# A change to a kernel

A Trainium2 kernel in raw Bass for eight cores. Each change is traced through the code before it is run; then its result is given, and at the end why.

## The inputs

From the reference program:

~~~python
D_MODEL = 1024
BATCH = 8
SEQ = 2048
DEPTH = 1
DEC_BATCH = 128
DEC_SEQ = 1
PAST_LEN = 16384
PAGE_SIZE = 128
D_CONV = D_MODEL
CONV_WIDTH = 31
D_POOL = D_MODEL
POOL_WINDOWS = (2, 4, 8, 16)
POOL_GROUPS = len(POOL_WINDOWS)
POOL_GW = D_POOL // POOL_GROUPS
POOL_MAX = 16
D_FF = ((8 * D_MODEL // 3 + 127) // 128) * 128
N_MOD = 9
D_IN = 2 * D_CONV + D_POOL + 2 * D_MODEL
DN_ALPHA = (2.0 * DEPTH) ** 0.25
DN_BETA = (8.0 * DEPTH) ** -0.25
FFN_RES = 0.5
LN_EPS = 1e-5
kernel_name = "gated_conv_pool_macaron_decoder_step"
def setup_inputs(seed: int = 0) -> dict:
    key = jax.random.key(seed)
    ks = jax.random.split(key, 32)
    f32 = jnp.float32
    def nrm(k, shape, scale):
        return jax.random.normal(k, shape, f32) * scale
    def gain(k, shape):
        return 1.0 + 0.05 * jax.random.normal(k, shape, f32)
    L = DEPTH
    return {
        "x_prompt": nrm(ks[0], (BATCH, SEQ, D_MODEL), 1.0),
        "x_sample": nrm(ks[1], (DEC_BATCH, DEC_SEQ, D_MODEL), 1.0),
        "state_conv": nrm(ks[2], (L, DEC_BATCH, CONV_WIDTH - 1, D_CONV), 0.5),
        "state_pool": nrm(ks[3], (L, DEC_BATCH, POOL_MAX - 1, D_POOL), 1.0),
        "c_prompt": nrm(ks[4], (BATCH, D_MODEL), 1.0),
        "c_sample": nrm(ks[5], (DEC_BATCH, D_MODEL), 1.0),
        "w_ada": nrm(ks[6], (L, D_MODEL, N_MOD * D_MODEL), 0.5 * D_MODEL ** -0.5),
        "b_ada": nrm(ks[7], (L, N_MOD * D_MODEL), 0.01),
        "ffn1_w_in": nrm(ks[8], (L, D_MODEL, 2 * D_FF), D_MODEL ** -0.5),
        "ffn1_w_out": nrm(ks[9], (L, D_FF, D_MODEL), DN_BETA * D_FF ** -0.5),
        "ln1_g": gain(ks[10], (L, D_MODEL)),
        "ln1_b": nrm(ks[11], (L, D_MODEL), 0.02),
        "w_in": nrm(ks[12], (L, D_MODEL, D_IN), D_MODEL ** -0.5),
        "conv_w": nrm(ks[13], (L, CONV_WIDTH, D_CONV), CONV_WIDTH ** -0.5),
        "conv_b": nrm(ks[14], (L, D_CONV), 0.02),
        "conv_ln_g": gain(ks[15], (L, D_CONV)),
        "conv_ln_b": nrm(ks[16], (L, D_CONV), 0.02),
        "w_conv_out": nrm(ks[17], (L, D_CONV, D_MODEL), D_CONV ** -0.5),
        "pool_w": nrm(ks[18], (L, POOL_GROUPS, POOL_GW, POOL_GW), POOL_GW ** -0.5),
        "pool_scale": 1.0 + 0.1 * jax.random.normal(ks[19], (L, D_POOL), f32),
        "w_pool_out": nrm(ks[20], (L, D_POOL, D_MODEL), D_POOL ** -0.5),
        "w_out": nrm(ks[21], (L, D_MODEL, D_MODEL), DN_BETA * D_MODEL ** -0.5),
        "ln2_g": gain(ks[22], (L, D_MODEL)),
        "ln2_b": nrm(ks[23], (L, D_MODEL), 0.02),
        "ffn2_w_in": nrm(ks[24], (L, D_MODEL, 2 * D_FF), D_MODEL ** -0.5),
        "ffn2_w_out": nrm(ks[25], (L, D_FF, D_MODEL), DN_BETA * D_FF ** -0.5),
        "ln3_g": gain(ks[26], (L, D_MODEL)),
        "ln3_b": nrm(ks[27], (L, D_MODEL), 0.02),
    }
~~~

## The kernel

This version passes the check below. Parts that the changes do not touch are left out, as marked.

~~~python
import numpy as np
from contextlib import ExitStack
import concourse.bass as bass
import concourse.mybir as mybir
from concourse.bass_utils import run_bass_kernel_spmd
F32 = mybir.dt.float32
BF16 = mybir.dt.bfloat16
AF = mybir.ActivationFunctionType
ALU = mybir.AluOpType
AX = mybir.AxisListType
D = 1024
KC = 8
DFF = 2816
FC = 22
NP = 1024
SW = 16
EPS = 1e-5
ALPHA = 2.0 ** 0.25
EPS_DN = EPS / (ALPHA * ALPHA)
POOL_W = (2, 4, 8, 16)
NSLOT = 4
SLOT = 4096
NQ = 4
NM = 256
NG = 32
ND = 9
GHAL = 8
UH = 6
UR = UH + NM
NTOEP = 7
FO = 4352
PV = {n: i for i, n in enumerate(
    ["ln1_g", "ln1_b", "ln2_g", "ln2_b", "ln3_g", "ln3_b", "conv_b", "cln_g", "cln_b", "pscale"])}
class Grp:
    def __init__(self, name, w, nb):
        self.name = name
        self.W = w
        self.NB = nb
        self.tiles = [(c, nb) for c in range(0, w, nb)]
        self.nt = len(self.tiles)
        self.s = w > NP
GA = Grp("a", 1044, 348)
GB = Grp("b", 1024, 512)
class Op:
    __slots__ = ("eng", "fn", "deps", "marked", "count", "dma_sem", "dma_val")
    def __init__(self, eng, fn, deps):
        self.eng = eng
        self.fn = fn
        self.deps = deps
        self.marked = False
        self.count = 0
        self.dma_sem = None
        self.dma_val = 0
def rect(x):
    if isinstance(x, tuple):
        return x
    es = 2 if x.dtype == BF16 else 4
    dims = x.ap
    row = dims[0][0]
    p0, f0 = divmod(x.offset, row)
    hi = f0 + 1
    for st, n in dims[1:]:
        hi += st * (n - 1)
    return (x.tensor.name, p0, p0 + dims[0][1], f0 * es, hi * es)
class Sched:
    ENGS = ("pe", "act", "dve", "pool", "sp")
    def __init__(self):
        self.ops = {e: [] for e in self.ENGS}
        self.rec = {}
        self.dma_counts = {}
        self.all_ops = []
    def add(self, eng, fn, reads=(), writes=(), dma_sem=None, n_dma=0):
        deps = []
        seen = set()
        op = Op(eng, fn, deps)
        def push(o):
            if id(o) not in seen:
                seen.add(id(o))
                deps.append(o)
        rr = [rect(x) for x in reads]
        ww = [rect(x) for x in writes]
        for n, p0, p1, b0, b1 in rr:
            for r in self.rec.get(n, ()):
                if r[5] and r[0] < p1 and p0 < r[1] and r[2] < b1 and b0 < r[3]:
                    push(r[4])
        for n, p0, p1, b0, b1 in ww:
            keep = []
            for r in self.rec.get(n, ()):
                if r[0] < p1 and p0 < r[1] and r[2] < b1 and b0 < r[3]:
                    push(r[4])
                    if p0 <= r[0] and r[1] <= p1 and b0 <= r[2] and r[3] <= b1:
                        continue
                keep.append(r)
            self.rec[n] = keep
        if dma_sem is not None:
            c = self.dma_counts.get(dma_sem, 0) + 16 * n_dma
            self.dma_counts[dma_sem] = c
            op.dma_sem = dma_sem
            op.dma_val = c
        for n, p0, p1, b0, b1 in rr:
            lst = self.rec.setdefault(n, [])
            if dma_sem is None:
                lst[:] = [r for r in lst if r[5] or r[4].eng != eng or r[4].dma_sem is not None
                          or (r[0], r[1], r[2], r[3]) != (p0, p1, b0, b1)]
            lst.append((p0, p1, b0, b1, op, False))
        for n, p0, p1, b0, b1 in ww:
            self.rec.setdefault(n, []).append((p0, p1, b0, b1, op, True))
        self.ops[eng].append(op)
        self.all_ops.append(op)
        return op
    def finalize(self):
        for op in self.all_ops:
            for d in op.deps:
                if d.dma_sem is None:
                    if d.eng == "pe" and op.eng == "pe":
                        continue
                    d.marked = True
        for e in self.ENGS:
            c = 0
            for op in self.ops[e]:
                if op.marked:
                    c += 1
                    op.count = c
    def emit(self, eng, handle, prog_sems, dma_sems):
        waited = {}
        for op in self.ops[eng]:
            need = {}
            for d in op.deps:
                if d.dma_sem is not None:
                    key, val, sem = ("dma", d.dma_sem), d.dma_val, dma_sems[d.dma_sem]
                else:
                    if d.eng == "pe" and eng == "pe":
                        continue
                    key, val, sem = ("eng", d.eng), d.count, prog_sems[d.eng]
                if waited.get(key, 0) < val:
                    waited[key] = val
                    need[key] = (sem, val)
            for sem, val in need.values():
                handle.wait_ge(sem, val)
            ins = op.fn(handle)
            if op.marked:
                ins.then_inc(prog_sems[eng], 1)
class Background:
    def __init__(self):
        self.gens = []
    def add(self, g):
        self.gens.append(g)
    def step(self, n=1):
        for _ in range(n):
            while self.gens:
                try:
                    next(self.gens[0])
                    break
                except StopIteration:
                    self.gens.pop(0)
    def drain(self):
        while self.gens:
            self.step()
def build_program():
    nc = bass.Bass("TRN2", target_bir_lowering=False)
    S = Sched()
    bg = Background()
    def din(name, shape):
        return nc.dram_tensor(name, list(shape), F32, kind="ExternalInput").ap()
    def dout(name, shape):
        return nc.dram_tensor(name, list(shape), F32, kind="ExternalOutput").ap()
    def dscr(name, shape, dt):
        return nc.dram_tensor(name, list(shape), dt, kind="Internal").ap()
    x_d = {"a": din("x_a", [KC, 128, GA.W]), "b": din("x_b", [KC, 128, GB.W])}
    sconv = din("sconv", [SW, 30, D])
    spool = din("spool", [SW, 15, D])
    sconvT = din("sconvT", [KC, 128, SW * 30])
    spoolT = din("spoolT", [KC, 128, SW * 15])
    c_all = din("c_all", [128, KC * 17])
    w_ada = din("w_ada", [18, 128, SLOT])
    ba_d = din("b_ada", [128, 72])
    pv_d = din("pvec", [128, 80])
    ffn_in_w = [din("ffn1_w_in", [11, 128, SLOT]), din("ffn2_w_in", [11, 128, SLOT])]
    ffn_out_w = [din("ffn1_w_out", [KC, 128, FC * 128]), din("ffn2_w_out", [KC, 128, FC * 128])]
    w_in = din("w_in", [10, 128, SLOT])
    w_co = din("w_conv_out", [2, 128, SLOT])
    w_po = din("w_pool_out", [2, 128, SLOT])
    w_o = din("w_out", [2, 128, SLOT])
    pool_w = din("pool_w", [128, 2048])
    cws_d = din("conv_ws", [128, KC * 31])
    cwv_d = din("conv_wv", [128, NG * 36])
    cpv_d = din("conv_pv", [128, 3 * NG])
    mask_d = din("mask", [128, 128])
    bo_d = din("bones", [128, 128])
    invc_d = din("invc", [128, 64])
    y_d = {"a": dout("y_a", [KC, 128, NP + SW]), "b": dout("y_b", [KC, 128, NP])}
    ncp_d = dout("ncp", [128, KC * 32])
    npp_d = dout("npp", [128, KC * NQ * UH])
    gls_d = dout("gls_o", [128, KC * SW])
    ups_d = dout("ups_o", [128, KC * SW])
    ncs_d = dout("ncs", [SW, 29, D])
    nps_d = dout("nps", [SW, 14, D])
    xr_d = {(n, i): dscr("xr%d%s" % (i, n), [KC, 128, g.W], F32)
            for n, g in (("a", GA), ("b", GB)) for i in (1, 2)}
    wp_dr = dscr("wp_dr", [2, 128, SLOT], BF16)
    tp_dr = dscr("tp_dr", [NG, 128, 36 * 32], BF16)
    es = ExitStack()
    with es:
        def sb(name, shape, dt=F32):
            return es.enter_context(nc.sbuf_tensor(name, list(shape), dt))
        ones_bf = sb("ones_bf", [128, 128], BF16)
        bones = sb("bones_sb", [128, 128], BF16)
        mask = sb("mask_sb", [128, 32, 4], BF16)
        cwv = sb("cwv", [128, NG, 36], BF16)
        cpv = sb("cpv", [128, 3, NG])
        pT = sb("pT", [128, 80])
        baT = sb("baT", [128, 72])
        cws = sb("cws", [128, KC, 31])
        modT = sb("modT", [128, 72, 17])
        cin = sb("cin", [128, KC, 17])
        cT = sb("cT", [128, KC, 17], BF16)
        invc = sb("invc_sb", [128, 4, 4, 4])
        epsT = sb("epsT", [128, 2])
        h_t = {"a": sb("hA", [128, KC, GA.W], BF16), "b": sb("hB", [128, KC, GB.W], BF16)}
        VB = sb("VB", [128, KC * GA.W])
        VS = sb("VS", [128, NG * (GHAL + NM)], BF16)
        ring = sb("ring", [128, NSLOT, SLOT], BF16)
        scr = [sb("scr0", [128, GA.W]), sb("scr1", [128, GA.W])]
        XS = sb("XS", [128, 3, GA.W])
        mean_sb = sb("mean_sb", [128, GA.W])
        rstd_sb = sb("rstd_sb", [128, GA.W])
        R = sb("R", [128, 22976], BF16)
        poolw = sb("poolw", [128, 4, 2, 256], BF16)
        ghalo = sb("ghalo", [128, NG, GHAL], BF16)
        uhalo = sb("uhalo", [128, KC, NQ, UH])
        gls = sb("gls", [128, KC, SW])
        ups = sb("ups", [128, KC, SW])
        ctx = sb("ctx", [128, KC, SW])
        mpv = sb("mpv", [128, KC, SW])
        csb = sb("csb", [128, KC, SW])
        sbf = sb("sbf", [128, KC, 2, SW], BF16)
        ncp_sb = sb("ncp_sb", [128, KC, NQ, 8])
        ts = sb("ts", [128, 6, SW])
        ps = es.enter_context(nc.psum_tensor("ps", [128, 8, 512], F32))
        def hid(g, j):
            return R[:, j * g.W:(j + 1) * g.W]
        pool3 = R[:, 0:8352]
        UPQ = R[:, 8352:8352 + 12576].bitcast(F32).rearrange("p (b q n) -> p b q n", b=6, q=NQ)
        glst = R[:, 20928:22976].rearrange("p (s n) -> p s n", s=2)
        scb = R[:, 20928:21952].rearrange("p (t a n) -> p t a n", t=2, a=2)
        slst = R[:, 18848:22944].rearrange("p (s g n) -> p s g n", s=4, g=4)
        GP = VS[:, :].rearrange("p (g n) -> p g n", n=GHAL + NM)
        tst = VS[:, 0:7 * 1152].rearrange("p (s n) -> p s n", n=1152)
        conv = VB[:, 0:8192].rearrange("p (g n) -> p g n", n=NM)
        sqc = [scr[i // 2][:, (i % 2) * 512:(i % 2) * 512 + 512] for i in range(4)]
        xs_bf = XS[:, :, :].rearrange("p s n -> p (s n)").bitcast(BF16)
        toep = [xs_bf[:, i * 1152:(i + 1) * 1152] for i in range(5)] + [
            poolw[:, :, :, :].rearrange("p a b n -> p (a b n)")[:, 0:1152], cwv[:, :, :].rearrange("p g n -> p (g n)")]
        def chunk(base, g, c):
            return base[:, c * g.W:(c + 1) * g.W]
        SEMS = {}
        def dma(eng, sem, pairs, reads, writes, **kw):
            SEMS.setdefault(sem, None)
            def fn(e):
                ins = None
                for (dst, src) in pairs:
                    ins = e.dma_start(out=dst, in_=src, **kw)
                    ins.then_inc(SEMS[sem], 16)
                return ins
            return S.add(eng, fn, reads=reads, writes=writes, dma_sem=sem, n_dma=len(pairs))
        def dk(name, i):
            return (name, 0, 1, i, i + 1)
        def aps(*xs):
            return [x for x in xs if not isinstance(x, (int, float))]
        def act(out, in_, func, bias=0.0, scale=1.0):
            S.add("act", lambda e: e.activation(out=out, in_=in_, func=func, bias=bias, scale=scale),
                  reads=[in_] + aps(bias, scale), writes=[out])
        def tt(out, in0, in1, op, eng="dve"):
            S.add(eng, lambda e: e.tensor_tensor(out=out, in0=in0, in1=in1, op=op), reads=[in0, in1], writes=[out])
        def stt(out, in0, scalar, in1, op0, op1):
            S.add("dve", lambda e: e.scalar_tensor_tensor(out=out, in0=in0, scalar=scalar, in1=in1, op0=op0, op1=op1),
                  reads=[in0, in1] + aps(scalar), writes=[out])
        def tsc(out, in0, s1, s2, op0, op1):
            S.add("dve", lambda e: e.tensor_scalar(out=out, in0=in0, scalar1=s1, scalar2=s2, op0=op0, op1=op1),
                  reads=[in0] + aps(s1, s2), writes=[out])
        def cpy(out, in_, eng="dve"):
            S.add(eng, lambda e: e.tensor_copy(out=out, in_=in_), reads=[in_], writes=[out])
        def mset(out, v, eng="dve"):
            S.add(eng, lambda e: e.memset(out, v), writes=[out])
        def pb(b, g):
            return ps[:, 3 * b:3 * b + g.nt, 0:g.NB]
        def pbs(b):
            return ps[:, 3 * b + 2, 328:344]
        def P3(ap, g):
            return ap.rearrange("p (t n) -> p t n", n=g.NB)
        def mm(outs, lhs, rhs, nk, order=None, mid=None):
            order = list(range(nk)) if order is None else list(order)
            for i, k in enumerate(order):
                lt, rt = lhs(k), rhs(k)
                if mid is not None and i == nk // 2:
                    mid()
                def fn(e, i=i, lt=lt, rt=rt):
                    ins = None
                    for o, c0, n in outs:
                        ins = e.matmul(o, lt, rt[:, c0:c0 + n], start=(i == 0), stop=(i == nk - 1))
                    return ins
                S.add("pe", fn, reads=[lt] + [rt[:, c0:c0 + n] for _, c0, n in outs], writes=[o for o, _, _ in outs])
        def bank(b, g):
            return [(ps[:, 3 * b + i, 0:n], c0, n) for i, (c0, n) in enumerate(g.tiles)]
        rctr = [0]
        def wblock(src, n=SLOT, key=()):
            s = rctr[0] % NSLOT
            rctr[0] += 1
            m = (n // 256) * 128
            for h, (a, z) in enumerate(((0, m), (m, n))):
                dst = ring[:, s, a:z]
                dma("pool", "w%d%d" % (s, h), [(dst, src[:, a:z])], list(key), [dst], max_dma_last_dim=8192)
            return s
        def sl(s, kn, cw):
            return ring[:, s, 0:kn * cw].rearrange("p (k n) -> p k n", n=cw)
        def modp(m, c):
            return modT[:, m * 8 + c, 0:1]
        def mods(m, c):
            return modT[:, m * 8 + c, 1:17]
        def pv(name, c):
            i = PV[name] * 8 + c
            return pT[:, i:i + 1]
        class Feed:
            def __init__(self, g, src, name, order, c0=0, n=None, slots=None, sem="xi"):
                n = g.W if n is None else n
                self.args = (g, src, name, order, c0, n, sem)
                self.slots = [XS[:, i, 0:n] for i in range(3)] if slots is None else slots
                self.at = 0
                self.got = {}
            def load(self):
                g, src, name, order, c0, n, sem = self.args
                if self.at < len(order):
                    i = self.at % len(self.slots)
                    oc = order[self.at]
                    ap = self.slots[i]
                    dma("sp", sem + str(i), [(ap, src[oc][:, c0:c0 + n])], [dk(name, oc)], [ap])
                    self.got[oc] = ap
                    self.at += 1
            def fill(self):
                while self.at < len(self.slots):
                    self.load()
        gate_f = {2: 0.5 / ALPHA, 5: 0.5 / ALPHA, 8: 0.5 / ALPHA}
        def ada_block(i):
            s = wblock(w_ada[i])
            bank = 6 + (i % 2)
            v = sl(s, KC, 512)
            def fn(e):
                ins = None
                for m in range(4):
                    for k in range(KC):
                        ins = e.matmul(ps[:, bank, m * 17:(m + 1) * 17], v[:, k, m * 128:(m + 1) * 128], cT[:, k, :],
                                       start=(k == 0), stop=(k == KC - 1))
                return ins
            S.add("pe", fn, reads=[ring[:, s, :], cT[:, :, :]], writes=[ps[:, bank, 0:68]])
            pieces = [(2 * i, 2, 0), (8 + 2 * i, 2, 34)] if i < 4 else [(4 * i, 4, 0)]
            for idx, n, o in pieces:
                src = ps[:, bank, o:o + n * 17].rearrange("p (m t) -> p m t", t=17)
                dst = modT[:, idx:idx + n, :]
                bb = baT[:, idx:idx + n].unsqueeze(2).to_broadcast([128, n, 17])
                m = idx // 8
                if m in (1, 4, 7):
                    stt(dst, src, 1.0, bb, ALU.add, ALU.add)
                elif m in gate_f:
                    stt(dst, src, gate_f[m], bb, ALU.mult, ALU.add)
                else:
                    tt(dst, src, bb, ALU.add)
        def h_main(g, c, src, mb, eng):
            hh = h_t[g.name]
            if eng == "dve":
                tsc(hh[:, c, 0:NP], src[:, 0:NP], modp(mb + 1, c), modp(mb, c), ALU.mult, ALU.add)
            else:
                act(hh[:, c, 0:NP], src[:, 0:NP], AF.Identity, bias=modp(mb, c), scale=modp(mb + 1, c))
        def h_samp(g, c, src, mb):
            if g.s:
                hh = h_t[g.name]
                t = ts[:, 4 + c % 2, :]
                tt(t, src[:, NP:NP + SW], mods(mb + 1, c), ALU.mult)
                tt(hh[:, c, NP:NP + SW], t, mods(mb, c), ALU.add)
        def setup():
            dma("sp", "s_c", [(cin[:, :, :], c_all.rearrange("p (c t) -> p c t", t=17))], [], [cin[:, :, :]])
            dma("sp", "s_p", [(baT[:, :], ba_d[:, :]), (pT[:, :], pv_d[:, :])], [], [baT[:, :], pT[:, :]])
            for i in range(4):
                o = VB[:, 2 * i * GA.W:(2 * i + 2) * GA.W].rearrange("p (c n) -> p c n", c=2)
                dma("sp", "s_x%d" % i, [(o, x_d["a"][2 * i:2 * i + 2].rearrange("c p n -> p c n"))], [], [o])
            mset(ones_bf[:, :], 1.0 / D)
            mset(epsT[:, 0:1], EPS)
            mset(epsT[:, 1:2], EPS_DN)
            mset(h_t["a"][:, :, NP + SW:GA.W], 0.0)
            act(cT[:, :, :], cin[:, :, :], AF.Silu)
            for m, f in gate_f.items():
                b = baT[:, m * 8:(m + 1) * 8]
                S.add("dve", lambda e, b=b, f=f: e.tensor_scalar_mul(out=b, in0=b, scalar1=f), reads=[b], writes=[b])
            for i in range(4):
                ada_block(i)
                for c in (2 * i, 2 * i + 1):
                    h_main(GA, c, chunk(VB, GA, c), 0, "dve")
                    h_samp(GA, c, chunk(VB, GA, c), 0)
        def consts_early():
            dma("pool", "s_w", [(mask[:, :, :], mask_d.rearrange("p (c q) -> p c q", q=4)),
                                (cwv[:, :, :], cwv_d.rearrange("p (g n) -> p g n", n=36))],
                [], [mask[:, :, :], cwv[:, :, :]])
            dma("sp", "s_k", [(cws[:, :, :], cws_d.rearrange("p (c k) -> p c k", k=31)),
                              (cpv[:, :, :], cpv_d.rearrange("p (r g) -> p r g", g=NG)),
                              (invc[:, :, :, :], invc_d.rearrange("p (g q m) -> p g q m", g=4, q=4))],
                [], [cws[:, :, :], cpv[:, :, :], invc[:, :, :, :]])
        def consts_late():
            dma("pool", "s_v", [(bones[:, :], bo_d[:, :])], [], [bones[:, :]])
        def build_toep(gi):
            o = tst[:, gi % 7, :]
            tt(o.rearrange("p (d c q) -> p d c q", d=ND, q=4), mask[:, :, :].unsqueeze(1).to_broadcast([128, ND, 32, 4]),
               cwv[:, gi, :].rearrange("p (d q) -> p d q", q=4).unsqueeze(2).to_broadcast([128, ND, 32, 4]), ALU.mult)
            dma("sp", "tw%d" % (gi % 7), [(tp_dr[gi], o)], [o], [dk("tp_dr", gi)])
        def gen_h0b():
            f = Feed(GB, x_d["b"], "x_b", list(range(KC)), slots=[XS[:, 0, 0:GB.W], XS[:, 1, 0:GB.W]])
            f.fill()
            for c in range(KC):
                h_main(GB, c, f.got[c], 0, "act")
                f.load()
                yield
        def sample_loads(src, n):
            o = VS[:, 0:2 * KC * n].bitcast(F32).rearrange("p (c n) -> p c n", n=n)
            dma("sp", "sx%d" % n, [(o, src.rearrange("c p n -> p c n"))], [], [o])
            return o
        def sample_conv_state(buf, c):
            a3 = buf[:, c, :].rearrange("p (s k) -> p s k", k=30)
            w = cws[:, c, 0:30].unsqueeze(1).to_broadcast([128, SW, 30])
            tt(a3, a3, w, ALU.mult)
            o = ctx[:, c, :]
            S.add("dve", lambda e: e.tensor_reduce(out=o, in_=a3, axis=AX.X, op=ALU.add), reads=[a3], writes=[o])
            b = pv("conv_b", c)
            S.add("dve", lambda e: e.tensor_scalar_add(out=o, in0=o, scalar1=b), reads=[o, b], writes=[o])
        def sample_pool_state(buf, c):
            w = POOL_W[c // 2]
            a3 = buf[:, c, :].rearrange("p (s k) -> p s k", k=15)[:, :, 16 - w:15]
            o = mpv[:, c, :]
            S.add("dve", lambda e: e.tensor_reduce(out=o, in_=a3, axis=AX.X, op=ALU.add), reads=[a3], writes=[o])
            if w > 2:
                S.add("dve", lambda e: e.tensor_scalar_mul(out=o, in0=o, scalar1=1.0 / w), reads=[o], writes=[o])
        def fold_loads():
            o = VS[:, FO:FO + SLOT].bitcast(F32)
            dma("sp", "s_pw", [(o, pool_w[:, :])], [], [o])
        def fold_scale():
            o = VS[:, FO:FO + SLOT].bitcast(F32)
            for i in range(8):
                f = 0.5 if i < 2 else 1.0
                tsc(poolw[:, i // 2, i % 2, :], o[:, i * 256:(i + 1) * 256], pv("pscale", i), f, ALU.mult, ALU.mult)
        def fold_src(half):
            o = 0 if half else FO
            return VS[:, o:o + SLOT]
        def fold_weight(half):
            dma("pool", "s_wp%d" % half, [(fold_src(half), w_po[half])], [], [fold_src(half)], max_dma_last_dim=8192)
# ... lines 452 to 457 left out
            def fn(e):
                ins = None
                for j in range(2):
                    ins = e.matmul(bk, poolw[:, gi, j, ic * 128:(ic + 1) * 128], wsrc[:, 2 * gi + j, :], start=(j == 0), stop=(j == 1))
                return ins
# ... lines 463 to 465 left out
        def shift_state():
            dma("sp", "sshift", [(ncs_d[:, :, :], sconv[:, 1:30, :]), (nps_d[:, :, :], spool[:, 1:15, :])], [], [])
# ... lines 468 to 481 left out
        def lnsum(g, i, r0, n):
            hh = h_t[g.name]
            return hh[:, 2 + 2 * i:4 + 2 * i, :].rearrange("p c n -> p (c n)").bitcast(F32)[:, r0:r0 + n]
# ... lines 485 to 509 left out
            def later():
                if first:
                    held_first[0] = (v, sq)
                    return
                for i, a in ((0, v), (1, sq)):
                    acc = lnsum(g, i, r0, n)
                    src = held_first[0][i] if held_first[0] is not None else acc
                    dst = hh[:, i, r0:r0 + n] if last else acc
                    tt(dst, src, a, ALU.add)
                held_first[0] = None
# ... lines 520 to 524 left out
        def flush_sums():
            while pend:
                pend.pop(0)()
        def ffn_out(g, f, gm, get, hook, mid=None):
            for oc in range(KC):
                s = wblock(ffn_out_w[f][oc], FC * 128)
                v = sl(s, FC, 128)
                b = oc % 2
                mm(bank(b, g), lambda k, v=v: v[:, k, :], lambda k: hid(g, k), FC, mid=mid and (lambda: mid(oc)))
                resid(g, pb(b, g), pbs(b), oc, gm, get(oc))
                hook(oc)
        def feeder(feed):
            def get(oc):
                ap = feed.got[oc]
                if oc > 0:
                    feed.load()
                return ap
            return get
        def ln_stats(g, c0, n):
            hh = h_t[g.name]
            a, b = hh[:, 0, c0:c0 + n], hh[:, 1, c0:c0 + n]
            p6, p7 = ps[:, 6, 0:n], ps[:, 7, 0:n]
            def st(e):
                e.matmul(p6, ones_bf[:, :], a, start=True, stop=True)
                return e.matmul(p7, ones_bf[:, :], b, start=True, stop=True)
            S.add("pe", st, reads=[a, b, ones_bf[:, :]], writes=[p6, p7])
            finish_stats(p6, p7, mean_sb[:, c0:c0 + n], rstd_sb[:, c0:c0 + n])
        def finish_stats(p6, p7, ms, rs_):
            act(ms, p6, AF.Copy)
            act(rs_, p6, AF.Square)
            tt(rs_, p7, rs_, ALU.subtract)
        def rstd_of(rs_, i):
            act(rs_, rs_, AF.Ln, bias=epsT[:, i:i + 1])
            act(rs_, rs_, AF.Exp, scale=-0.5)
# ... lines 559 to 591 left out
        def pieces(b, g, c0, c1):
            out = []
            while c0 < c1:
                t, o = divmod(c0, g.NB)
                n = min(c1 - c0, g.NB - o)
                out.append((ps[:, 3 * b + t, o:o + n], c0, n))
                c0 += n
            return out
        UORD = (6, 0, 4, 2, 7, 1, 5, 3)
        def wpk(h):
            return ("wp_dr", 0, 1, 8 * h, 8 * h + 8)
        def mixer(g, x1name, x1src):
# ... lines 604 to 606 left out
            def pooled(c):
                return pool3[:, c * g.W:(c + 1) * g.W]
            def siluln(c):
                return chunk(VS, g, c)
            def merged(c):
                return pool3[:, c * g.W:(c + 1) * g.W]
            mset(GP[:, :, 0:GHAL], 0.0) if first else cpy(GP[:, :, 0:GHAL], ghalo[:, :, :])
            def glu_move(c):
                st = glst[:, c % 2, :]
                pairs = [(GP[:, 4 * c + i, GHAL:], st[32 * i:32 * i + 32, :].rearrange("c (q m) -> c q m", q=NQ)) for i in range(4)]
                dma("sp", "gr%d" % (c % 2), pairs, [st], [GP[:, 4 * c:4 * c + 4, GHAL:]])
            def tload(gi):
                if gi < NG:
                    o = toep[gi % NTOEP]
                    dma("sp", "tl%d" % (gi % NTOEP), [(o, tp_dr[gi])], [dk("tp_dr", gi)], [o])
# ... lines 622 to 653 left out
                def cmm(e):
                    ins = None
                    for t in range(2):
                        gi = 2 * u + t
                        for d in range(ND):
                            ins = e.matmul(ps[:, bk, t * NM:(t + 1) * NM], toep[gi % NTOEP][:, d * 128:(d + 1) * 128],
                                           GP[:, gi, GHAL - d:GHAL - d + NM], start=(d == 0), stop=(d == ND - 1))
                    return ins
# ... lines 662 to 682 left out
            for i, c in enumerate(UORD):
# ... lines 684 to 690 left out
                U, P, Q = UPQ[:, 3 * b], UPQ[:, 3 * b + 1], UPQ[:, 3 * b + 2]
# ... lines 692 to 736 left out
            def gate_mm(oc, s):
                v = sl(s, KC, 512)
                cc = oc % 4
                mm(bank(0, g), lambda k: v[:, k, cc * 128:(cc + 1) * 128], hrhs, KC)
                act(P3(scr[oc % 2][:, 0:g.W], g), pb(0, g), AF.Tanh, scale=0.5)
            def conv_stats(e):
                ins = None
                for t in range(2):
                    ins = e.matmul(ps[:, 6, :], bones[:, :], scb[:, t].rearrange("p a n -> p (a n)"), start=(t == 0), stop=(t == 1))
                return ins
            ms, rsd = mean_sb[:, 512:512 + NM], rstd_sb[:, 512:512 + NM]
            def conv_norm():
                S.add("pe", conv_stats, reads=[scb[:, :, :, :], bones[:, :]], writes=[ps[:, 6, :]])
                finish_stats(ps[:, 6, 0:NM], ps[:, 6, NM:512], ms, rsd)
                rstd_of(rsd, 0)
# ... lines 752 to 779 left out
                def fn(e):
                    ins = None
                    for c in range(KC):
                        ins = e.matmul(so, ones_bf[:, :], sbf[:, c].rearrange("p a n -> p (a n)"), start=(c == 0), stop=(c == KC - 1))
                    return ins
# ... lines 785 to 850 left out
            def stat_mm(c):
                def fn(e):
                    e.matmul(p6, ones_bf[:, :], hh[:, c, c0:c0 + n], start=(c == 0), stop=(c == KC - 1))
                    return e.matmul(p7, ones_bf[:, :], h_t["a"][:, c, c0:c0 + n], start=(c == 0), stop=(c == KC - 1))
                S.add("pe", fn, reads=[hh[:, c, c0:c0 + n], h_t["a"][:, c, c0:c0 + n], ones_bf[:, :]], writes=[p6, p7])
# ... lines 856 to 887 left out
        def hook_f1in_a(j):
            if j == 1:
                consts_early()
            if j >= 2 and j % 2 == 0 and j <= 12:
                ada_block(4 + (j - 2) // 2)
            if j in (15, 19):
                ada_block(10 + (j - 15) // 4)
            if j >= 6:
                build_toep(2 * (j - 6))
                build_toep(2 * (j - 6) + 1)
            if j == 20:
                consts_late()
        ffn_in(GA, 0, hook_f1in_a)
        h0b = gen_h0b()
        def hook_f1out_a(oc):
            next(h0b, None)
            if oc == 0:
                next(h0b, None)
            if oc in (1, 4):
                ada_block(12 + oc // 4)
# ... lines 908 to 930 left out
        def hook_f1out_b(oc):
            if oc == 2:
                fold_weight(1)
            if oc:
                fold_step(2 * oc)
                fold_step(2 * oc + 1)
        def mid_f1out_b(oc):
            if oc == 1:
                fold_step(0)
                fold_step(1)
# ... lines 941 to 951 left out
        def hook_f2in_a(j):
            bg.step(1)
            if j in (4, 9):
                ada_block(16 + j // 9)
            if j == 16:
                shift_state()
# ... lines 958 to 967 left out
        prog_sems = {k: es.enter_context(nc.semaphore("prog_" + k)) for k in Sched.ENGS}
        for n in list(SEMS):
            SEMS[n] = es.enter_context(nc.semaphore("d_" + n))
        with nc.Block() as block:
            @block.tensor
            def _(e):
                S.emit("pe", e, prog_sems, SEMS)
            @block.scalar
            def _(e):
                S.emit("act", e, prog_sems, SEMS)
            @block.vector
            def _(e):
                S.emit("dve", e, prog_sems, SEMS)
            @block.gpsimd
            def _(e):
                S.emit("pool", e, prog_sems, SEMS)
            @block.sync
            def _(e):
                S.emit("sp", e, prog_sems, SEMS)
                for n, total in S.dma_counts.items():
                    e.wait_ge(SEMS[n], total)
    return nc
_NC_CACHE = {}
def _consts():
    mask = np.zeros((128, 32, 4), np.float32)
    bones = np.zeros((128, 128), np.float32)
    for p in range(128):
        mask[p, p // 4, :] = 1.0
        bones[p, p % 4::4] = 1.0 / D
    invc = np.zeros((128, 4, 4, 4), np.float32)
    for g, w in enumerate(POOL_W):
        for q in range(4):
            for m in range(4):
                invc[:, g, q, m] = 1.0 / min(w, 4 * m + q + 1)
    return mask.reshape(128, 128), bones, invc.reshape(128, 64)
def _tile_w(w, cw):
    k, n = w.shape
    return np.ascontiguousarray(w.reshape(k // 128, 128, n // cw, cw).transpose(2, 1, 0, 3).reshape(n // cw, 128, (k // 128) * cw))
def _tile_ffn(w):
    a = w.reshape(KC, 128, 2, 11, 256).transpose(3, 1, 0, 2, 4)
    return np.ascontiguousarray(a.reshape(11, 128, SLOT))
def _fm(v):
    return np.ascontiguousarray(v.reshape(-1, 128).T)
def make_in_maps(x_prompt, x_sample, state_conv, state_pool, c_prompt, c_sample,
# ... lines 1012 to 1020 left out
    V = np.zeros((32, 4, NG, ND, 4), np.float32)
# ... lines 1022 to 1069 left out
def kernel(**inputs):
# ... lines 1071 to 1075 left out
    R = res.results
# ... lines 1077 to 1095 left out
~~~

## The check

Each version is built for the chip and then run in the instruction-level simulator with its race detector on. The run must end, and the outputs must be finite and agree with the reference within bounds. A version can fail by a data race, a semaphore race, a deadlock, NaN or inf, wrong values, a read of memory that it has not written, or a refusal by the build. The simulator fills memory that was never written with NaN and refuses most reads of bytes that still belong to an earlier tile.

## Change 1, to the kernel above

~~~diff
--- before.py
+++ after.py
@@ -228,6 +228,7 @@
         poolw = sb("poolw", [128, 4, 2, 256], BF16)
         ghalo = sb("ghalo", [128, NG, GHAL], BF16)
         uhalo = sb("uhalo", [128, KC, NQ, UH])
+        xtra = sb("xtra", [128, 40000], BF16)
         gls = sb("gls", [128, KC, SW])
         ups = sb("ups", [128, KC, SW])
         ctx = sb("ctx", [128, KC, SW])
~~~

### Trace

1. The diff has one hunk. It adds `xtra = sb("xtra", [128, 40000], BF16)` between `uhalo` and `gls`. It touches SBUF allocation only: one new tensor, 128 partitions, 40000 elements of 2 bytes. No instruction, semaphore, PSUM bank, DRAM tensor or index changes.

2. What does the line allocate? `sb` is `es.enter_context(nc.sbuf_tensor(name, list(shape), dt))`, and the tensor stays live until `es` exits, after the whole program is emitted. Its size is 40000 * 2 = 80000 bytes per partition. No name `xtra` exists elsewhere in the printed lines, so nothing is shadowed.

3. Is any allocation released before `xtra` is entered, so that space might be reused? Every `sb` call enters the same `ExitStack`, and the block that uses the tensors, `with nc.Block() as block:`, is indented inside `with es:`. All tensors are therefore live together and their sizes add up. `UPQ`, `GP`, `toep`, `conv` and the like are views of `R`, `VS`, `XS`, `VB`, `scr`, `poolw` and `cwv` and add nothing.

4. Sum of the small tensors before `hA`, in bytes per partition: `ones_bf` 256, `bones_sb` 256, `mask_sb` 256, `cwv` 32 * 36 * 2 = 2304, `cpv` 384, `pT` 320, `baT` 288, `cws` 8 * 31 * 4 = 992, `modT` 72 * 17 * 4 = 4896, `cin` 544, `cT` 272, `invc_sb` 256, `epsT` 8. Running total: 11032.

5. Sum of the large tensors: `hA` 8 * 1044 * 2 = 16704, `hB` 16384, `VB` 8352 * 4 = 33408, `VS` 32 * 264 * 2 = 16896, `ring` 4 * 4096 * 2 = 32768, `scr0` and `scr1` 2 * 4176 = 8352, `XS` 3 * 4176 = 12528, `mean_sb` 4176, `rstd_sb` 4176, `R` 22976 * 2 = 45952, `poolw` 4096. These come to 195440, and the running total is 206472.

6. Sum of the rest without the new line: `ghalo` 512, `uhalo` 8 * 4 * 6 * 4 = 768, `gls`, `ups`, `ctx`, `mpv`, `csb` and `sbf` 512 each = 3072, `ncp_sb` 1024, `ts` 384. These come to 5760. Total before the change: 212232 bytes per partition.

7. Against which limit? The Trainium skill, "SBUF — State Buffer", gives 224 KiB active per partition on trn2, about 208 KiB usable after the 16 KiB descriptor scratch. 208 KiB is 212992 bytes. The kernel before the change fits with 212992 - 212232 = 760 bytes left, which agrees with its having built. Padding of small tensors could use some of those 760 bytes, but it cannot make room.

8. With `xtra` the total is 212232 + 80000 = 292232 bytes. This is 79240 bytes over 212992. Could a looser limit save it? The full physical 224 KiB is 229376 bytes, and the overrun is still 62856. Even the 256 KiB address stride, 262144 bytes, is exceeded by 30088. No reading of the limit admits the tensor.

9. Where would the allocation run out? Before `xtra` the sum through `uhalo` is 206472 + 512 + 768 = 207752 bytes, leaving 5240. A request for 80000 bytes does not fit there, whatever comes after it. If the allocator places tensors only at the end, the same sum fails.

10. Could an unused tensor be dropped before it is placed? No printed line reads or writes `xtra`, but raw Bass gives each tensor its place when `nc.sbuf_tensor` is entered, before any instruction exists. The printed code has no pass that removes an unused tensor. Nor is there a lifetime-based allocator here: the kernel manages its own overlaps by hand through views.

11. Would any runtime fault come earlier? The access records in `Sched` are keyed by tensor name and byte range inside the tensor, and none names `xtra`. Dependencies, marks, counts and DMA totals are unchanged, so no new race, wait or unwritten read arises. The left-out lines (among them `conv_unit`, `gen_ln`, `resid` and `tail`) are not touched and cannot shrink the sum; further `sb` calls there could only raise it.

12. Weighing: one fault, certain on every schedule, and met during `build_program` before any instruction is simulated. The forecast is that the build refuses the kernel for lack of SBUF space, at the `xtra` allocation or when the allocations are totalled.

Verdict before the run: the build refuses it (chance of passing: 1 in 100).

### Result

The version was refused by the build.

~~~text
AssertionError: ran out of SBUF while allocating tensor xtra (dt.bfloat16[128, 40000]); need 80000B, have 4960B (base=224384, top=229344)
  line 1073, in kernel: _NC_CACHE["nc"] = build_program()
  line 231, in build_program: xtra = sb("xtra", [128, 40000], BF16)
  line 205, in sb: return es.enter_context(nc.sbuf_tensor(name, list(shape), dt))
~~~

## Why change 1 failed

Another version passed the same check. Against the failing version:

~~~diff
--- before.py
+++ after.py
@@ -228,7 +228,7 @@
         poolw = sb("poolw", [128, 4, 2, 256], BF16)
         ghalo = sb("ghalo", [128, NG, GHAL], BF16)
         uhalo = sb("uhalo", [128, KC, NQ, UH])
-        xtra = sb("xtra", [128, 40000], BF16)
+        xtra = sb("xtra", [128, 64], BF16)
         gls = sb("gls", [128, KC, SW])
         ups = sb("ups", [128, KC, SW])
         ctx = sb("ctx", [128, KC, SW])
~~~

The added line `xtra = sb("xtra", [128, 40000], BF16)` asks for 40000 * 2 = 80000 bytes per partition. `sb` enters every tensor into the one `ExitStack`, and nothing is released while the program is built, so the sizes add up.

The message puts the allocation base at 224384 and the top at 229344, which leaves 4960 bytes. The request exceeds that by 75040 bytes, and the assertion stops `build_program` at that line. The tensors after it, `gls` through `ts`, are never reached. They need another 4480 bytes.

The rule comes from the message: the request must fit between base and top. The skill page on SBUF gives the same budget in round figures, 224 KiB active less 16 KiB of descriptor scratch. That the base counts this scratch is likely: 224384 - 16384 = 208000, close to the 207752 bytes that the printed shapes give.

The repair shrinks the same tensor to `[128, 64]`, or 128 bytes. With the 4480 bytes behind it, the need is 4608 of 4960. This removes the overrun itself and does not merely quiet the check. Nothing printed reads or writes `xtra`, so the repaired kernel computes what it did before.

On a chip. The build refuses this version, so no program exists and nothing reaches a chip.

The trace in hindsight. The forecast was right. Step 8 decided it, with step 9 placing the stop at `xtra`.

Step 7, "760 bytes left": false. The message leaves 4960 bytes before `xtra`, and the tensors after `uhalo` take 4480, so at most 480 are left.

Step 9, "leaving 5240": false. The message says 4960. Of the 280 bytes between, 32 are the top (229344 against 229376). Padding to 32 bytes, likely, would give 120 more, and 128 stay unexplained.

Step 8's "79240 bytes over" inherits that error: 80000 + 4480 - 4960 is 79520. The margin is far too large for this to matter.

The result settles step 9's open "If the allocator places tensors only at the end": it stops at `xtra` itself. It also settles step 10's doubt, since an unused tensor is charged. No step rested on left-out lines.

To carry over. When a change adds an SBUF tensor to a raw kernel whose tensors all stay live in one `ExitStack`, add up the bytes per partition in allocation order against the usable limit, even if nothing uses the tensor. Treat a hand sum as good only to a few hundred bytes, since here it differed from the allocator's remaining space by 280.
